# A change to a kernel

A Trainium2 kernel in raw Bass. Each change is traced through the code before it is run; then its result is given, and at the end why.

## The inputs

From the reference program:

~~~python
D_MODEL = 1024
BATCH = 1
SEQ = 1024
DEPTH = 2
DEC_BATCH = 8
DEC_SEQ = 4
PAST_LEN = 8192
PAGE_SIZE = 128
N_EVEN = (DEPTH + 1) // 2
N_ODD = DEPTH // 2
MLA_HEADS = 8
MLA_NOPE = 64
MLA_ROPE = 32
MLA_V = 64
MLA_Q_LORA = 384
MLA_KV_LORA = 256
MLA_WIDTH = MLA_HEADS * MLA_V
MLA_SCALE = (MLA_NOPE + MLA_ROPE) ** -0.5
ROPE_THETA = 10000.0
S5_GROUPS = 32
S5_GROUP_CH = 16
S5_STATE = 64
S5_WIDTH = S5_GROUPS * S5_GROUP_CH
NSA_HEADS = 16
NSA_KV_GROUPS = 2
NSA_REP = NSA_HEADS // NSA_KV_GROUPS
NSA_HEAD_DIM = 64
NSA_WIDTH = NSA_HEADS * NSA_HEAD_DIM
NSA_KV_WIDTH = NSA_KV_GROUPS * NSA_HEAD_DIM
NSA_BLOCK = 64
NSA_TOPK = 16
NSA_WINDOW = 512
NSA_QCHUNK = 64
NSA_SCALE = NSA_HEAD_DIM ** -0.5
FORCED_BONUS = float(NSA_REP + 1)
Q_BLOCK = 128
EPS = 1e-6
EVEN_SIZES = (MLA_Q_LORA, MLA_KV_LORA, MLA_ROPE, MLA_WIDTH, S5_WIDTH, S5_WIDTH)
EVEN_IN = sum(EVEN_SIZES)
ODD_SIZES = (NSA_WIDTH,) + (NSA_KV_WIDTH,) * 6 + (3 * NSA_HEADS, NSA_WIDTH)
ODD_IN = sum(ODD_SIZES)
~~~

The reference program's inputs, by name, type and shape:

~~~text
x_prompt: float32 [1, 1024, 1024]
x_sample: float32 [8, 4, 1024]
cache_mla: float32 [1, 640, 128, 288]
state_s5: float32 [1, 8, 32, 64, 2]
cache_nsa_kv: float32 [1, 640, 128, 4, 2, 64]
state_nsa_win: float32 [1, 8, 512, 2, 2, 64]
page_table: int32 [8, 64]
norm_even: float32 [1, 1024]
w_in_even: float32 [1, 1024, 2208]
mla_g_q: float32 [1, 384]
mla_g_kv: float32 [1, 256]
mla_w_uq: float32 [1, 384, 8, 96]
mla_w_uk: float32 [1, 256, 8, 64]
mla_w_uv: float32 [1, 256, 8, 64]
s5_lambda_re: float32 [1, 32, 64]
s5_lambda_im: float32 [1, 32, 64]
s5_log_dt: float32 [1, 32]
s5_b_re: float32 [1, 32, 64, 16]
s5_b_im: float32 [1, 32, 64, 16]
s5_c_re: float32 [1, 32, 16, 64]
s5_c_im: float32 [1, 32, 16, 64]
s5_d: float32 [1, 32, 16]
s5_w_glu: float32 [1, 512, 512]
s5_b_glu: float32 [1, 512]
w_out_even: float32 [1, 1024, 1024]
norm_odd: float32 [1, 1024]
w_in_odd: float32 [1, 1024, 2864]
nsa_pe_k: float32 [1, 64, 64]
nsa_pe_v: float32 [1, 64, 64]
nsa_phi1_k: float32 [1, 4096, 64]
nsa_phi2_k: float32 [1, 64, 64]
nsa_phi1_v: float32 [1, 4096, 64]
nsa_phi2_v: float32 [1, 64, 64]
w_out_odd: float32 [1, 1024, 1024]
norm_final: float32 [1024]
~~~

## The kernel

This version passes the check below. Parts that the changes do not touch are left out, as marked.

~~~python
from contextlib import ExitStack
import numpy as np
import concourse.bass as bass
import concourse.mybir as mybir
F32 = mybir.dt.float32
I32 = mybir.dt.int32
ALU = mybir.AluOpType
ACT = mybir.ActivationFunctionType
AX = mybir.AxisListType.X
ds = bass.ds
P = 128
D_MODEL, SEQ, DB, DT = 1024, 1024, 8, 4
NS = DB * DT
NTOK = SEQ + NS
NTILE = SEQ // P
KD = D_MODEL // P
PAST, PAGE = 8192, 128
NPAGE = PAST // PAGE
POOL = (DB * NPAGE * 5 + 3) // 4
EPS = 1e-6
NEG = -1e30
MH, NOPE, ROPE, MV = 8, 64, 32, 64
QL, KVL = 384, 256
ROW = KVL + ROPE
# ... lines 25 to 33 left out
NH, NG, HD = 16, 2, 64
# ... lines 35 to 37 left out
KVW = NG * HD
# ... lines 39 to 41 left out
BLK, WIN = 64, 512
# ... lines 43 to 45 left out
        self.engine, self.sem, self.n = engine, sem, 0
# ... lines 47 to 70 left out
class TilePrep:
    def __init__(self, nc, c, S, x, h, hT, st, g):
        self.nc, self.c, self.S, self.x, self.h, self.hT, self.st, self.g = nc, c, S, x, h, hT, st, g
# ... lines 74 to 76 left out
        nc, S, st = self.nc, self.S, self.st
# ... lines 78 to 82 left out
        nc, S, st = self.nc, self.S, self.st
# ... lines 84 to 89 left out
    def turn(self, pe, n):
        nc, S = self.nc, self.S
        pe.wait_ge(S["rs"], 2)
        for k in range(KD):
            t = nc.tensor.transpose(self.c["bank"][:, k // 4, (k % 4) * n:(k % 4 + 1) * n], self.h[:n, k * P:(k + 1) * P], self.c["ident"][:n, :n])
        t.then_inc(S["T"], 1)
    def turned(self, dve, n):
        nc, S = self.nc, self.S
        dve.wait_ge(S["T"], 1)
        for b in range(2):
            nc.vector.tensor_tensor(self.hT[:, 4 * b:4 * b + 4, :n], self.c["bank"][:, b, :4 * n].rearrange("p (k t) -> p k t", k=4),
                                    self.g[:, 4 * b:4 * b + 4].unsqueeze(2).broadcast_to((P, 4, n)), ALU.mult).then_inc(S["hT"], 1)
    def alone(self, n, src):
        nc, S = self.nc, self.S
# ... lines 104 to 122 left out
        def sb(name, shape):
            return ctx.enter_context(nc.sbuf_tensor(name, shape, F32))
# ... lines 125 to 133 left out
        rows = sb("ev_rows", [P, ROW])
# ... lines 135 to 140 left out
        S = {n: cleared(nc, ctx, "ev_s_" + n) for n in names}
        bank = c["bank"]
# ... lines 143 to 200 left out
                        t = nc.tensor.transpose(bank[:, 7, k * n:(k + 1) * n], cqn[:n, k * P:(k + 1) * P], c["ident"][:n, :n])
                    pe.wait_ge(S["rows"], 1)
                    for k in range(2):
                        t = nc.tensor.transpose(bank[:, 2, k * n:(k + 1) * n], rows[:n, k * P:(k + 1) * P], c["ident"][:n, :n])
                    t = nc.tensor.transpose(bank[:QD, 2, 2 * n:3 * n], rows[:n, ROW - QD:ROW], c["ident"][:n, :n])
# ... lines 206 to 254 left out
    bank = c["bank"]
# ... lines 256 to 284 left out
                t = nc.tensor.transpose(pT_ps[:, b * P:(b + 1) * P], p[:, u % 2, b * P:(b + 1) * P], c["ident"][:])
# ... lines 286 to 351 left out
def mla_prompt(nc, a, d, c, act_t):
    cqT, ckvT, krT, oa, qlat, qrope = (act_t[k] for k in ("cqT", "ckvT", "krT", "oa", "qlat", "qrope"))
    bank = c["bank"]
    with ExitStack() as ctx:
        ctx.callback(nc.all_engine_barrier)
        def sb(name, shape):
            return ctx.enter_context(nc.sbuf_tensor(name, shape, F32))
# ... lines 359 to 369 left out
        S = {n: cleared(nc, ctx, "mp_s_" + n) for n in ["tab", "w", "pre", "ev"] + ATT_SEMS}
        half = ROPE // 2
# ... lines 372 to 377 left out
        with nc.Fori(0, MH) as h:
            with nc.Block() as block:
# ... lines 380 to 387 left out
                parts = ((0, 512), (512, 512), (SEQ, NS))
# ... lines 389 to 400 left out
                        t = nc.tensor.transpose(bank[:NOPE, 7, k * P:(k + 1) * P], wk[:, k, :], c["ident"][:])
# ... lines 402 to 419 left out
                        nc.vector.tensor_tensor(qT[NOPE:QD, t0:t0 + n], rt[NOPE:QD, 0, :n], rt[NOPE:QD, 1, :n], ALU.add).then_inc(S["ev"], 1)
                        dve.wait_ge(S["ev"], j + 1)
                    dve.wait_ge(S["pre"], 4)
                    nc.vector.tensor_copy(v[:].rearrange("p i e -> p (i e)"), bank[:, 6, :]).then_inc(S["ev"], 1)
                    nc.vector.tensor_copy(wkT[:].rearrange("p k e -> p (k e)"), bank[:NOPE, 7, 0:2 * P]).then_inc(S["ev"], 1)
# ... lines 425 to 439 left out
def mla_sample(nc, a, d, c, act_t):
    ckvT, krT, oa, qlat, qrope = (act_t[k] for k in ("ckvT", "krT", "oa", "qlat", "qrope"))
    bank = c["bank"]
    NQ = MH * DT
    GP = 4
    NG4 = NPAGE // GP
    with ExitStack() as ctx:
        ctx.callback(nc.all_engine_barrier)
        def sb(name, shape):
            return ctx.enter_context(nc.sbuf_tensor(name, shape, F32))
        pg = sb("ms_pg", [P, NPAGE, ROW])
# ... lines 451 to 470 left out
        S = {n: cleared(nc, ctx, "ms_s_" + n) for n in names}
        s_group = [cleared(nc, ctx, f"ms_s_group{i}") for i in range(NG4)]
        def load_group(eng, b, gi):
            pages = [eng.value_load(c["pages"][0:1, ds(b * NPAGE + GP * gi + j, 1)], min_val=0, max_val=POOL - 1) for j in range(GP)]
# ... lines 475 to 501 left out
        with nc.Fori(0, DB) as b:
            with nc.Block() as block:
# ... lines 504 to 528 left out
                def _(pe):
                    def turn(gi):
                        pe.wait_ge(s_group[gi], 16 * GP)
                        if gi >= 2:
                            pe.wait_ge(S["kT"], 2 * (gi - 1))
                            pe.wait_ge(S["kR"], gi - 1)
                        for j in range(GP):
                            for k in range(2):
                                nc.tensor.transpose(bank[:, 3 * (gi % 2) + k, j * P:(j + 1) * P], pg[:, GP * gi + j, k * P:(k + 1) * P], c["ident"][:])
                            t = nc.tensor.transpose(bank[:QD, 3 * (gi % 2) + 2, j * P:(j + 1) * P], pg[:, GP * gi + j, ROW - QD:ROW], c["ident"][:])
                        t.then_inc(S["tr"], 1)
# ... lines 540 to 564 left out
                            t = nc.tensor.transpose(bank[:, 1 + gi % 2, j * NQ:(j + 1) * NQ], s[:, (GP * gi + j) * P:(GP * gi + j + 1) * P], c["ident"][:NQ, :NQ])
                        t.then_inc(S["pt"], 1)
                    pe.wait_ge(S["exp"], 1)
                    nc.tensor.transpose(bank[:DT, 3, 0:NQ], sn[:], c["ident"][:NQ, :NQ]).then_inc(S["pt"], 1)
# ... lines 569 to 582 left out
                        t = nc.tensor.transpose(bank[:, 5, k * NQ:(k + 1) * NQ], ol[:, k * P:(k + 1) * P], c["ident"][:NQ, :NQ])
# ... lines 584 to 645 left out
def s5_matrices(nc, a, d, c, m):
    bank = c["bank"]
    with ExitStack() as ctx:
        ctx.callback(nc.all_engine_barrier)
        def sb(name, shape):
            return ctx.enter_context(nc.sbuf_tensor(name, shape, F32))
# ... lines 652 to 679 left out
        s_zero = cleared(nc, ctx, "sm_s_zero")
# ... lines 681 to 686 left out
        with nc.Block() as block:
# ... lines 688 to 723 left out
                        t = nc.tensor.transpose(bank[:, 0, (2 * i + hf) * P:(2 * i + hf + 1) * P], c_in[:, i, hf, :], c["ident"][:])
# ... lines 725 to 728 left out
                        t = nc.tensor.transpose(bank[:, 4 * i + k // 4, (k % 4) * P:(k % 4 + 1) * P], xb[:, i, k].rearrange("p j q -> p (j q)"), c["ident"][:])
# ... lines 730 to 742 left out
            def _(dve):
# ... lines 744 to 754 left out
                turn = 6.283185307179586
# ... lines 756 to 821 left out
    bank = c["bank"]
# ... lines 823 to 827 left out
        def sb(name, shape):
            return ctx.enter_context(nc.sbuf_tensor(name, shape, F32))
# ... lines 830 to 839 left out
        S = {n: cleared(nc, ctx, "sp_s_" + n) for n in names}
        for hf in range(2):
# ... lines 842 to 925 left out
def s5_sample(nc, a, d, c, m, hlast):
    bank = c["bank"]
    out, binT, toep = m["out"], m["binT"], m["toep"]
    LO = P - DT * SC
    with ExitStack() as ctx:
        ctx.callback(nc.all_engine_barrier)
        def sb(name, shape):
            return ctx.enter_context(nc.sbuf_tensor(name, shape, F32))
# ... lines 934 to 942 left out
        S = {n: cleared(nc, ctx, "ss_s_" + n) for n in names}
        with nc.Block() as block:
# ... lines 945 to 960 left out
                    x = nc.tensor.transpose(bank[:, 0, i * P:(i + 1) * P], st_in[:, :, i], c["ident"][:])
# ... lines 962 to 975 left out
                    nc.tensor.transpose(bank[:, 4, i * P:(i + 1) * P], hl[:, i].rearrange("p b k -> p (b k)"), c["ident"][:])
                    x = nc.tensor.transpose(bank[:NPAIR, 5, i * P:(i + 1) * P], hlast[:, i, :], c["ident"][:])
# ... lines 978 to 985 left out
            def _(dve):
# ... lines 987 to 990 left out
                for i in range(2):
                    V.tensor_copy(h0[:, i], bank[:, 0, i * P:(i + 1) * P].rearrange("p (b k) -> p k b", b=DB)).then_inc(S["h0"], 1)
# ... lines 993 to 999 left out
                for i in range(2):
                    V.tensor_tensor(hl[:, i].rearrange("p b k -> p k b"), t[:, 2 * i], bank[:, 2 + i, 0:NPAIR * DB].rearrange("p (k b) -> p k b", b=DB), ALU.add).then_inc(S["hl"], 1)
# ... lines 1002 to 1004 left out
def even_output(nc, a, d, c, act_t):
    zaT, zbT, oa = act_t["zaT"], act_t["zbT"], act_t["oa"]
    bank = c["bank"]
    with ExitStack() as ctx:
        ctx.callback(nc.all_engine_barrier)
        def sb(name, shape):
            return ctx.enter_context(nc.sbuf_tensor(name, shape, F32))
# ... lines 1012 to 1023 left out
        S = {n: cleared(nc, ctx, "eo_s_" + n) for n in names}
# ... lines 1025 to 1031 left out
        for j, n in ((0, 512), (1, 512), (2, NS)):
            with nc.Block() as block:
# ... lines 1034 to 1051 left out
                def _(act):
                    for e in range(4):
                        act.wait_ge(S["mm"], e + 1)
                        if e >= 2:
                            act.wait_ge(S["dv"], 2 * (e - 1))
                        nc.scalar.activation(sg[:, e % 2, :n], bank[:, e, :n], ACT.Sigmoid, bias=bg[:, e:e + 1]).then_inc(S["sg"], 1)
# ... lines 1058 to 1070 left out
        def iteration(after=None, now=None, before=None):
            with nc.Block() as block:
# ... lines 1073 to 1093 left out
                                t = nc.tensor.transpose(bank[:, 0, k * n:(k + 1) * n], sg[:n, 0, k * P:(k + 1) * P], c["ident"][:n, :n])
                            t.then_inc(S["T"], 1)
                @block.scalar
                def _(act):
                    if after:
                        n, tok0, i = after[:3]
                        nc.scalar.activation(sg[:n, 0, :], oa[:n, ds(i, 1), :].rearrange("p i e -> p (i e)"), ACT.Copy).then_inc(S["T"], 1)
                        if now:
                            act.wait_ge(S["o"], 2)
                        nc.scalar.activation(mixb[:, :, :n], zbT[:, :, ds(tok0, n)], ACT.Copy).then_inc(S["mix"], 1)
                @block.vector
                def _(dve):
                    if now:
# ... lines 1107 to 1110 left out
                        for hf in range(2):
                            dve.wait_ge(S["o"], hf + 1)
                            cols = slice(hf * 512, (hf + 1) * 512)
                            nc.vector.tensor_tensor(x1[:n, cols], bank[:n, 1 + hf, :], x[:n, cols], ALU.add).then_inc(S["x1"], 1)
# ... lines 1115 to 1122 left out
        iteration(after=prompt(0))
        iteration(after=prompt(1), now=prompt(0))
        with nc.Fori(1, NTILE - 1) as i:
            iteration(after=(P, (i + 1) * P, i + 1), now=prompt(i), before=(P, (i - 1) * P, i - 1))
        iteration(after=sample, now=prompt(NTILE - 1), before=prompt(NTILE - 2))
        iteration(now=sample, before=prompt(NTILE - 1))
        iteration(before=sample)
def odd_projection(nc, a, d, c, o):
    kv, ksT, kwT, gate, kTs = (o[k] for k in ("kv", "ksT", "kwT", "gate", "kTs"))
    bank = c["bank"]
    chunks = ((0, 512), (512, 6 * KVW + 3 * NH), (6 * KVW + 3 * NH, 6 * KVW + 3 * NH + 512), (6 * KVW + 3 * NH + 512, ODD_TOK))
    with ExitStack() as ctx:
        ctx.callback(nc.all_engine_barrier)
        def sb(name, shape):
            return ctx.enter_context(nc.sbuf_tensor(name, shape, F32))
# ... lines 1138 to 1142 left out
        tk = sb("op_tk", [P, 6 * KVW])
# ... lines 1144 to 1147 left out
        names = ["x", "ss", "ms", "sd", "rs", "T", "hT", "tok", "q", "tk", "z", "qs", "T2", "kT", "st", "gate", "kv", "nt"]
        S = {n: cleared(nc, ctx, "op_s_" + n) for n in names}
        s_rows = cleared(nc, ctx, "op_s_rows")
        s_zero = cleared(nc, ctx, "op_s_zero")
        with nc.Block() as block:
            @block.vector
            def _(dve):
                for dst in (ksT, kwT):
                    nc.vector.memset(dst[HD:HQ], 0.0).then_inc(s_zero, 1)
            @block.sync
            def _(sp):
# ... lines 1159 to 1161 left out
                sp.wait_ge(s_zero, 2)
                for gg in range(NG):
                    sp.dma_start(ksT[HD:HD + 1, gg, :], a["c_kpos"]).then_inc(s_w, 16)
                    sp.dma_start(kwT[HD:HD + 1, gg, :], a["c_kpos"]).then_inc(s_w, 16)
                sp.wait_ge(s_w, 16 * (KD + 5))
        prep = TilePrep(nc, c, S, x, h, hT, st, g)
        def tile(n, tok0, i, prompt, following=None):
            with nc.Block() as block:
                @block.sync
                def _(sp):
                    if prompt:
                        prep.load(sp, P, following(sp))
                    else:
                        sp.dma_start(a["o_nsa_rows_prompt"][0, 0].rearrange("(i p) k g d -> p i (k g d)", p=P), kv[:, :, 0:512]).then_inc(s_rows, 16)
                        sp.dma_start(a["o_nsa_win_prompt"][0, 0].rearrange("(i p) k g d -> p i (k g d)", p=P), kv[:, NTILE - WIN // P:, 512:768]).then_inc(s_rows, 16)
# ... lines 1177 to 1181 left out
                    if not prompt:
                        sp.wait_ge(S["tk"], 2)
                        sp.dma_start(a["o_nsa_rows_sample"][0].rearrange("b t k g d -> (b t) (k g d)"), tk[:n, 0:512]).then_inc(s_rows, 16)
                        for b in range(DB):
                            sp.dma_start(a["o_nsa_win_sample"][0, b, WIN - DT:WIN].rearrange("t k g d -> t (k g d)"), tk[DT * b:DT * (b + 1), 512:768]).then_inc(s_rows, 16)
                        sp.wait_ge(s_rows, 16 * (DB + 3))
                @block.gpsimd
                def _(pool):
                    if prompt:
                        pool.wait_ge(S["tk"], 2)
                        nc.gpsimd.tensor_copy(kv[:, ds(i, 1), :].rearrange("p i c -> p (i c)"), tk[:]).then_inc(S["kv"], 1)
                @block.scalar
                def _(act):
# ... lines 1195 to 1199 left out
                    for j in range(2):
                        act.wait_ge(S["tok"], 3 + j)
                        nc.scalar.activation(zs[:n, 512 * j:512 * (j + 1)], bank[:n, 4 + j, :], ACT.Silu).then_inc(S["z"], 1)
                @block.tensor
                def _(pe):
# ... lines 1205 to 1208 left out
                    if prompt:
                        prep.turn(pe, P)
# ... lines 1211 to 1216 left out
                    if prompt:
                        for j in range(4):
                            lo = (2 * KVW if j < 2 else 4 * KVW) + (j % 2) * HD
                            t = nc.tensor.transpose(bank[:HD, 2, j * n:(j + 1) * n], tk[:n, lo:lo + HD], c["ident"][:n, :n])
                    else:
                        for j in range(2):
                            t = nc.tensor.transpose(bank[:, 2, j * n:(j + 1) * n], tk[:n, (2 + 2 * j) * KVW:(3 + 2 * j) * KVW], c["ident"][:n, :n])
# ... lines 1224 to 1228 left out
                        prep.norm(dve, P)
                    dve.wait_ge(S["tok"], 1)
                    V.tensor_copy(tk[:n, 0:512], bank[:n, 2, :]).then_inc(S["tk"], 1)
                    dve.wait_ge(S["tok"], 2)
                    V.tensor_copy(tk[:n, 512:768], bank[:n, 3, 0:256]).then_inc(S["tk"], 1)
                    for j in range(2):
                        dve.wait_ge(S["q"], j + 1)
                        V.tensor_scalar(qS[:, 4 * j:4 * j + 4, :n], bank[:, 6 + j, :4 * n].rearrange("p (e t) -> p e t", e=4), NSA_SCALE, None, ALU.mult).then_inc(S["qs"], 1)
                    if prompt:
                        prep.turned(dve, P)
                    dve.wait_ge(S["T2"], 1)
                    if prompt:
                        for j, dst in enumerate((ksT, kwT)):
                            V.tensor_copy(dst[:HD, :, ds(tok0, n)], bank[:HD, 2, 2 * j * n:2 * (j + 1) * n].rearrange("p (g t) -> p g t", g=2)).then_inc(S["kT"], 1)
                    else:
                        V.tensor_copy(kTs[:].rearrange("p j t -> p (j t)"), bank[:, 2, 0:2 * n]).then_inc(S["kT"], 1)
        prep.alone(P, d["x1"][0:P, :])
        with nc.Fori(0, NTILE) as i:
            tile(P, i * P, i, True, lambda sp: d["x1"][ds(sp.snap((i + 1) % NTILE) * P, P), :])
            next_iteration(nc, S.values())
        prep.alone(NS, d["x1"][SEQ:NTOK, :])
        tile(NS, SEQ, NTILE, False)
def compress(nc, a, d, c, o):
# ... lines 1252 to 1257 stand in the diff
            return ctx.enter_context(nc.sbuf_tensor(name, shape, F32))
# ... lines 1259 to 1286 stand in the diff
            def _(pool):
                nc.gpsimd.memset(phi[BLK:, :, :, 0:HD], 0.0).then_inc(s_zero, 1)
            def load_weights(eng, half):
                rows = slice(half * BLK, (half + 1) * BLK)
                for kind, (p1, p2, pe) in enumerate((("nsa_phi1_k", "nsa_phi2_k", "nsa_pe_k"), ("nsa_phi1_v", "nsa_phi2_v", "nsa_pe_v"))):
                    eng.dma_start(phi[rows, kind, :, half * HD:(half + 1) * HD], a[p1][0].rearrange("(r x) m -> r x m", x=HD)).then_inc(s_w, 16)
                    eng.dma_start(phi2[rows, kind, :], a[p2][0]).then_inc(s_w, 16)
                    eng.dma_start(pe_sb[rows, kind, :], a[pe][0]).then_inc(s_w, 16)
# ... lines 1295 to 1327 stand in the diff
                    t = nc.tensor.transpose(bank[:2 * NTILE, 6, gg * HD:(gg + 1) * HD], vT[:, gg, :], c["ident"][:HD, :HD])
                t.then_inc(S["out"], 1)
# ... lines 1330 to 1342 stand in the diff
        with nc.Fori(0, DB) as b:
# ... lines 1344 to 1391 stand in the diff
            next_iteration(nc, [*S.values(), *s_half[1]])
        with nc.Block() as block:
            @block.sync
            def _(sp):
                for queue in range(2):
                    sp.wait_ge(s_half[0][queue], 16 * QP)
def nsa_prompt(nc, a, d, c, o):
    kv, ksT, kwT, gate, kcp, vcp, oall = (o[k] for k in ("kv", "ksT", "kwT", "gate", "kcp", "vcp", "oall"))
    bank = c["bank"]
    NC = 2 * NTILE
    with ExitStack() as ctx:
        ctx.callback(nc.all_engine_barrier)
        def sb(name, shape):
            return ctx.enter_context(nc.sbuf_tensor(name, shape, F32))
        qT = sb("np_q", [P, SEQ])
        gh = sb("np_gh", [P, 3, NTILE])
        cmask = sb("np_cmask", [P, NTILE, NC])
        sc = sb("np_sc", [P, NTILE, NC])
        cm = sb("np_cm", [P, 3, NTILE])
        pcT = sb("np_pcT", [P, SEQ])
        coef = sb("np_coef", [P, 2])
        buf = {"p": sb("np_p", [P, 2, SEQ]), "pT": sb("np_pT", [P, 2, SEQ]), "nmax": sb("np_nmax", [P, 2]),
# ... lines 1414 to 1416 left out
        s_zero = cleared(nc, ctx, "np_s_zero")
        S = {n: cleared(nc, ctx, "np_s_" + n) for n in ["q", "cs", "cx", "ce", "cp", "ct", "ctt", "cv"] + ATT_SEMS}
        with nc.Block() as block:
            @block.sync
            def _(sp):
                sp.dma_start(cmask[:], a["c_cmask"]).then_inc(s_tab, 16)
                sp.wait_ge(s_zero, 2)
                for gg in range(NG):
                    sp.dma_start(kcp[HD:HD + 1, gg, :], a["c_cpos"]).then_inc(s_tab, 16)
# ... lines 1426 to 1429 left out
            def _(dve):
                nc.vector.memset(qT[HD:HQ], 0.0).then_inc(s_zero, 1)
                nc.vector.memset(kcp[HD:HQ], 0.0).then_inc(s_zero, 1)
                nc.vector.memset(pcT[:], 0.0).then_inc(s_zero, 1)
                dve.wait_ge(s_zero, 3)
        for gg in range(NG):
            with nc.Fori(gg * NR, (gg + 1) * NR) as h:
                with nc.Block() as block:
# ... lines 1438 to 1441 left out
                    def pe_before(pe):
                        pe.wait_ge(S["q"], 32)
                        for i in range(NTILE):
                            t = nc.tensor.matmul(bank[:, 7, i * NC:(i + 1) * NC], qT[:HQ, i * P:(i + 1) * P], kcp[:HQ, gg, :], start=True, stop=True)
# ... lines 1446 to 1448 left out
                    def cmp_max(dve, link):
                        V = nc.vector
                        dve.wait_ge(S["cs"], 1)
                        link(V.tensor_tensor(sc[:], bank[:, 7, 0:NTILE * NC].rearrange("p (i n) -> p i n", i=NTILE), cmask[:], ALU.add))
                        link(V.tensor_reduce(cm[:, 0], sc[:], AX, ALU.max))
                        link(V.tensor_scalar(cm[:, 0], cm[:, 0], -1e20, None, ALU.max))
                        V.tensor_tensor(sc[:], sc[:], cm[:, 0].unsqueeze(2).broadcast_to((P, NTILE, NC)), ALU.subtract).then_inc(S["cx"], 1)
# ... lines 1456 to 1458 left out
                    def cmp_norm(dve, link):
# ... lines 1460 to 1465 left out
                        V.tensor_tensor(sc[:], sc[:], cm[:, 2].unsqueeze(2).broadcast_to((P, NTILE, NC)), ALU.mult).then_inc(S["cp"], 1)
                    def cmp_turn(half):
                        def f(pe):
                            pe.wait_ge(S["cp"], 1)
                            if half:
                                pe.wait_ge(S["ctt"], 1)
                            for i in range(4):
                                t = nc.tensor.transpose(bank[:NC, 7, i * P:(i + 1) * P], sc[:, 4 * half + i, :], c["ident"][:])
                            t.then_inc(S["ct"], 1)
                        return f
                    def cmp_turned(half):
                        def f(dve, link):
                            dve.wait_ge(S["ct"], half + 1)
                            nc.vector.tensor_copy(pcT[:NC, half * 512:(half + 1) * 512], bank[:NC, 7, :]).then_inc(S["ctt"], 1)
                        return f
                    def cmp_values(pe):
                        pe.wait_ge(S["ctt"], 2)
                        for i in range(NTILE):
                            for lo in range(0, P, HD):
                                t = nc.tensor.matmul(bank[lo:lo + HD, 7, i * HD:(i + 1) * HD], pcT[:, i * P + lo:i * P + lo + HD], vcp[:, gg * HD:(gg + 1) * HD], start=True, stop=True)
# ... lines 1486 to 1502 left out
                    for i in range(NTILE):
                        units.append({"q0": i * P, "nblk": i + 1, "kT": ksT[:HQ, gg, :], "masks": [(i * P, c["causal"][:])], "finish": finish(i, 1),
                                      "v": lambda b: kv[:, b, 3 * KVW + gg * HD:3 * KVW + (gg + 1) * HD]})
                    for i in range(NTILE):
                        b0 = max(0, i - WIN // P)
                        masks = [((i - b0) * P, c["causal"][:])] + ([(0, c["winlow"][:])] if i >= WIN // P else [])
                        units.append({"q0": i * P, "nblk": i - b0 + 1, "kT": kwT[:HQ, gg, b0 * P:], "masks": masks, "finish": finish(i, 2),
                                      "v": lambda b, b0=b0: kv[:, b0 + b, 5 * KVW + gg * HD:5 * KVW + (gg + 1) * HD]})
# ... lines 1511 to 1517 left out
def nsa_sample(nc, a, d, c, o):
    kTs, kcT, vc = (o[k] for k in ("kTs", "kcT", "vc"))
    bank = c["bank"]
    NQ = NH * DT
    GP = 4
# ... lines 1523 to 1527 left out
    with ExitStack() as ctx:
        ctx.callback(nc.all_engine_barrier)
        def sb(name, shape):
            return ctx.enter_context(nc.sbuf_tensor(name, shape, F32))
        qall = sb("ns_qall", [P, NR, NS])
        q = sb("ns_q", [P, NQ])
        pg = sb("ns_pg", [P, NPAGE, 2 * KVW])
# ... lines 1535 to 1546 left out
        same = sb("ns_same", [NQ, NQ])
# ... lines 1548 to 1565 left out
        s_zero = cleared(nc, ctx, "ns_s_zero")
        names = ["q", "new", "cs", "cx", "ce", "pc", "pcT", "imp", "sel", "co", "tr", "kT", "sc", "s", "mx", "exp", "pt", "pT", "pv", "ob", "st", "dv",
                 "wt", "wk", "ws", "wx", "we", "wp", "wpT", "wo", "nk", "sb"]
        S = {n: cleared(nc, ctx, "ns_s_" + n) for n in names}
        s_group = [cleared(nc, ctx, f"ns_s_group{i}") for i in range(NG4)]
        def load_group(eng, b, gi, js=range(GP)):
            pages = [eng.value_load(c["pages"][0:1, ds(b * NPAGE + GP * gi + j, 1)], min_val=0, max_val=POOL - 1) for j in js]
            for j, page in zip(js, pages):
                eng.dma_start(pg[:, GP * gi + j, :], a["cache_nsa_kv"][0, ds(page, 1)].rearrange("a p k g d -> (a p) (k g d)")[:, 2 * KVW:4 * KVW]).then_inc(s_group[gi], 16)
# ... lines 1575 to 1577 left out
        def load_next(eng, b, queue):
            nxt = eng.snap((b + 1) % DB)
            for gi in range(queue, AHEAD, 2):
                eng.wait_ge(S["pv"], gi + 1)
                eng.sem_clear(s_group[gi])
                load_group(eng, nxt, gi)
        with nc.Block() as block:
            @block.scalar
            def _(act):
# ... lines 1587 to 1589 left out
                for gg in range(NG):
                    act.dma_start(qall[gg * HD:(gg + 1) * HD], d["qT"].rearrange("(g r x) t -> g x r t", g=NG, x=HD)[gg][:, :, SEQ:NTOK]).then_inc(s_w, 16)
# ... lines 1592 to 1599 left out
            def _(dve):
                nc.vector.memset(q[:], 0.0).then_inc(s_zero, 1)
                dve.wait_ge(s_zero, 1)
        with nc.Fori(0, DB) as b:
            with nc.Block() as block:
                @block.sync
                def _(sp):
                    sp.dma_start(win[:], a["state_nsa_win"][0, ds(b, 1)].rearrange("b (i p) k g d -> p (b i) (k g d)", p=P)).then_inc(S["new"], 16)
                    sp.dma_start(vnew[:, 0, :], a["o_nsa_rows_sample"][0, ds(b, 1)].rearrange("b t k g d -> (b t) (k g d)")[:, 3 * KVW:4 * KVW]).then_inc(S["new"], 16)
                    sp.dma_start(vnew[:, 1, :], a["o_nsa_win_sample"][0, ds(b, 1), WIN - DT:WIN].rearrange("b t k g d -> (b t) (k g d)")[:, KVW:2 * KVW]).then_inc(S["new"], 16)
# ... lines 1610 to 1612 left out
                def _(pool):
                    pool.wait_ge(S["sel"], 1)
                    for gi in range(NG4):
                        pool.wait_ge(S["s"], gi + 1)
                        cols = s[:, gi * 512:(gi + 1) * 512].rearrange("p (n k) -> p n k", k=BLK)
                        nc.gpsimd.tensor_tensor(cols, cols, selb[:, gi * 8:(gi + 1) * 8].unsqueeze(2).broadcast_to((NQ, 512 // BLK, BLK)), ALU.add).then_inc(S["sb"], 1)
                @block.scalar
                def _(act):
                    act.wait_ge(S["cx"], 1)
                    nc.scalar.activation(pc[:], pc[:], ACT.Exp, bias=st[:, 0:1], accum_out=st[:, 1:2]).then_inc(S["ce"], 1)
                    def keys(gi):
                        act.wait_ge(S["tr"], gi + 1)
                        if gi >= 2:
                            act.wait_ge(S["sc"], gi - 1)
                        nc.scalar.activation(kT[:, gi % 2, :], bank[:, gi % 2, :], ACT.Copy).then_inc(S["kT"], 1)
                    keys(0)
                    act.wait_ge(S["wx"], 1)
                    nc.scalar.activation(sw[:], sw[:], ACT.Exp, bias=wmax[:, 2:3], accum_out=wden[:, 0:1]).then_inc(S["we"], 1)
                    nc.scalar.activation(sn[:, 1], sn[:, 1], ACT.Exp, bias=wmax[:, 2:3], accum_out=wden[:, 1:2]).then_inc(S["we"], 1)
# ... lines 1632 to 1637 left out
                    nc.scalar.activation(sn[:, 0], sn[:, 0], ACT.Exp, bias=st[:, 4:5], accum_out=gden[:, NG4:NG4 + 1]).then_inc(S["exp"], 1)
                    for gi in range(NG4):
                        cols = slice(gi * 512, (gi + 1) * 512)
                        nc.scalar.activation(s[:, cols], s[:, cols], ACT.Exp, bias=st[:, 4:5], accum_out=gden[:, gi:gi + 1]).then_inc(S["exp"], 1)
# ... lines 1642 to 1646 left out
                def _(pe):
                    ident = c["ident"]
# ... lines 1649 to 1653 left out
                    def turn(gi):
                        pe.wait_ge(s_group[gi], 16 * GP)
                        if gi >= 2:
                            pe.wait_ge(S["kT"], gi - 1)
                        for j in range(GP):
                            t = nc.tensor.transpose(bank[:, gi % 2, j * P:(j + 1) * P], pg[:, GP * gi + j, 0:KVW], ident[:])
                        t.then_inc(S["tr"], 1)
# ... lines 1661 to 1679 left out
                    for gi in range(1, NG4):
# ... lines 1681 to 1683 left out
                        if gi == SIDE:
# ... lines 1685 to 1691 left out
                            nc.tensor.transpose(bank[:DT, 6, 256:256 + NQ], sn[:, 1], ident[:NQ, :NQ]).then_inc(S["wp"], 1)
# ... lines 1693 to 1695 left out
                            nc.tensor.matmul(bank[:NQ, 7, 0:KVW], pnT[:, 1, :], vnew[:, 1, :], start=False, stop=True).then_inc(S["wo"], 1)
# ... lines 1697 to 1704 left out
                    nc.tensor.transpose(bank[:DT, 6, 0:NQ], sn[:, 0], ident[:NQ, :NQ]).then_inc(S["pt"], 1)
# ... lines 1706 to 1717 left out
                def _(dve):
                    link = Chain(dve, S["dv"])
                    V = nc.vector
                    def output(branch, b_ix, r, col=0):
                        for gg in range(NG):
                            rows = slice(gg * NQ // 2, (gg + 1) * NQ // 2)
                            V.tensor_scalar(ob[rows, branch, :], bank[rows, b_ix, col + gg * HD:col + (gg + 1) * HD], r[rows], None, ALU.mult).then_inc(S["ob"], 1)
                    for gg in range(NG):
                        rows = slice(gg * HD, (gg + 1) * HD)
                        V.tensor_copy(q[rows, gg * NQ // 2:(gg + 1) * NQ // 2].rearrange("p (r t) -> p r t", t=DT), qall[rows, :, ds(b * DT, DT)]).then_inc(S["q"], 1)
# ... lines 1728 to 1802 left out
def odd_output(nc, a, d, c, o):
    gate, oall = o["gate"], o["oall"]
    bank = c["bank"]
    with ExitStack() as ctx:
        ctx.callback(nc.all_engine_barrier)
        def sb(name, shape):
            return ctx.enter_context(nc.sbuf_tensor(name, shape, F32))
# ... lines 1810 to 1822 left out
        S = {n: cleared(nc, ctx, "oo_s_" + n) for n in names}
# ... lines 1824 to 1842 left out
                t = nc.tensor.transpose(bank[:, k // 4, (k % 4) * n:(k % 4 + 1) * n], m[:n, k * P:(k + 1) * P], c["ident"][:n, :n])
# ... lines 1844 to 1855 left out
        def main_add(dve, n):
            dve.wait_ge(S["x"], 16)
            for hf in range(2):
                dve.wait_ge(S["mm"], hf + 1)
                cols = slice(hf * 512, (hf + 1) * 512)
# ... lines 1861 to 1876 left out
        def iteration(after=None, now=None, before=None):
# ... lines 1878 to 1923 left out
        iteration(after=(P, 0, prompt_rows(0)))
        iteration(after=(P, P, prompt_rows(1)), now=(P, 0))
        with nc.Fori(1, NTILE - 1) as i:
            iteration(after=(P, (i + 1) * P, prompt_rows(i + 1)), now=(P, i * P), before=(P, prompt_out(i - 1)))
        iteration(after=(NS, SEQ, sample_rows), now=(P, (NTILE - 1) * P), before=(P, prompt_out(NTILE - 2)))
        iteration(now=(NS, SEQ), before=(P, prompt_out(NTILE - 1)))
        iteration(before=(NS, lambda sp: a["o_y_sample"].rearrange("b t d -> (b t) d")))
def build(nc, a):
# ... lines 1932 to 1941 left out
    with ExitStack() as ctx:
        def sb(name, shape, dt=F32):
            return ctx.enter_context(nc.sbuf_tensor(name, shape, dt))
        c = {"ident": sb("ident", [P, P]), "causal": sb("causal", [P, P]), "winlow": sb("winlow", [P, P]),
             "pages": sb("pages", [1, DB * NPAGE], I32),
             "bank": ctx.enter_context(nc.psum_tensor("bank", [P, 8, 512], F32))}
        load_constants(nc, a, c)
        with ExitStack() as even:
            def ev(name, shape):
# ... lines 1951 to 1968 left out
        with ExitStack() as odd:
# ... lines 1970 to 1973 left out
            with ExitStack() as keys:
# ... lines 1975 to 1980 left out
                o["oall"] = odd.enter_context(nc.sbuf_tensor("oall", [P, NTILE, NW], F32, side="right"))
# ... lines 1982 to 1984 left out
def constants():
# ... lines 1986 to 1988 left out
    half = ROPE // 2
# ... lines 1990 to 1993 left out
    step = np.arange(DT)
# ... lines 1995 to 2045 left out
~~~

## The check

Each version is built for the chip and then run in the instruction-level simulator with its race detector on. The run must end, and the outputs must be finite and agree with the reference within bounds. A version can fail by a data race, a semaphore race, a deadlock, NaN or inf, wrong values, a read of memory that it has not written, or a refusal by the build. The simulator fills memory that was never written with NaN and refuses most reads of bytes that still belong to an earlier tile.

## Change 1, to the kernel above

~~~diff
--- before.py
+++ after.py
@@ -1252,6 +1252,7 @@
     kv, kcT, vc, kcp, vcp = (o[k] for k in ("kv", "kcT", "vc", "kcp", "vcp"))
     bank = c["bank"]
     HP = NPAGE // 2
+    NC = 2 * NTILE
     with ExitStack() as ctx:
         ctx.callback(nc.all_engine_barrier)
         def sb(name, shape):
@@ -1259,28 +1260,33 @@
         phi = sb("cm_phi", [P, 2, HD, P])
         phi2 = sb("cm_phi2", [P, 2, HD])
         pe_sb = sb("cm_pe", [P, 2, HD])
-        bias = sb("cm_bias", [P, 2])
-        pg = sb("cm_pg", [P, 2, HP, 2 * KVW])
-        hid = sb("cm_hid", [P, 2, 2 * HP])
+        bias = sb("cm_bias", [HD, P])
+        ones = sb("cm_ones", [HD, 2 * HP])
+        pg = sb("cm_pg", [P, 2, 2, HP, KVW])
+        hid = sb("cm_hid", [P, 2, P])
+        hidT = sb("cm_hidT", [P, 2, 2, 2 * HP])
         vT = sb("cm_vT", [HD, NG, 2 * NTILE])
         s_w = cleared(nc, ctx, "cm_s_w")
         s_zero = cleared(nc, ctx, "cm_s_zero")
-        names = ["acc", "hid", "out", "ev", "dv"]
+        names = ["acc", "hid", "tr", "hidT", "out", "ev", "dv"]
         S = {n: cleared(nc, ctx, "cm_s_" + n) for n in names}
         s_half = [[cleared(nc, ctx, f"cm_s_half{i}{j}") for j in range(2)] for i in range(2)]
         QP = HP // 2
         UN = 4
-        def load_half(eng, queue, b, hf):
+        def load_half(eng, kind, queue, b, hf):
             for j in range(queue * QP, (queue + 1) * QP, UN):
-                pages = [eng.value_load(c["pages"][0:1, ds(b * NPAGE + hf * HP + j + i, 1)], min_val=0, max_val=POOL - 1) for i in range(UN)]
+                _, pages = nc.values_load_multi_w_load_instructions(c["pages"][0:1, ds(b * NPAGE + hf * HP + j, UN)], engines=[kind], min_val=0, max_val=POOL - 1)
                 for i, page in enumerate(pages):
-                    eng.dma_start(pg[:, hf, j + i, :],
-                                  a["cache_nsa_kv"][0, ds(page, 1)].rearrange("a p k g d -> (a p) (k g d)")[:, 0:2 * KVW]).then_inc(s_half[hf][queue], 16)
-        def hidden(kind, n, rhs):
-            for half in range(2):
-                cols = slice(half * HD, (half + 1) * HD)
-                for x in range(HD):
-                    t = nc.tensor.matmul(bank[cols, kind, 0:n], phi[:, kind, x, cols], rhs(x), start=x == 0, stop=x == HD - 1)
+                    eng.dma_start(pg[:, hf, :, j + i, :],
+                                  a["cache_nsa_kv"][0, ds(page, 1)].rearrange("a p k g d -> (a p) k (g d)")[:, 0:2, :]).then_inc(s_half[hf][queue], 16)
+        SP, AC = mybir.EngineType.SP, mybir.EngineType.Activation
+        def hidden(out, n, step, parts, cols):
+            for m in range(parts):
+                kind = 2 * m // parts
+                nc.tensor.matmul(out[m * step:m * step + n], ones[kind * 32:kind * 32 + 1, 0:n], bias[kind * 32:kind * 32 + 1, :], start=True, stop=False)
+            for x in range(HD):
+                for m in range(parts):
+                    t = nc.tensor.matmul(out[m * step:m * step + n], cols(m, x), phi[:, 2 * m // parts, x, :], start=False, stop=x == HD - 1)
             return t
         with nc.Block() as block:
             @block.gpsimd
@@ -1295,33 +1301,36 @@
             @block.sync
             def _(sp):
                 load_weights(sp, 0)
-                load_half(sp, 0, 0, 0)
+                load_half(sp, SP, 0, 0, 0)
             @block.scalar
             def _(act):
                 load_weights(act, 1)
-                load_half(act, 1, 0, 0)
+                load_half(act, AC, 1, 0, 0)
                 act.wait_ge(S["acc"], 1)
-                nc.scalar.activation(bias[:, 0:1], bank[:, 0, 0:1], ACT.Copy).then_inc(S["hid"], 1)
-                nc.scalar.activation(bias[:, 1:2], bank[:, 1, 0:1], ACT.Copy).then_inc(S["hid"], 1)
-                act.wait_ge(S["acc"], 3)
-                act.wait_ge(S["hid"], 2)
                 for kind in range(2):
-                    nc.scalar.activation(hid[:, kind, 0:2 * NTILE], bank[:, kind, 0:2 * NTILE], ACT.Silu, bias=bias[:, kind:kind + 1]).then_inc(S["hid"], 1)
+                    nc.scalar.activation(bias[kind * 32:kind * 32 + 1, :], bank[kind * 32:kind * 32 + 1, 0, 0:P], ACT.Copy).then_inc(S["hid"], 1)
+                act.wait_ge(S["acc"], 2)
+                for m in range(4):
+                    nc.scalar.activation(hid[32 * m:32 * m + NTILE, 0, :], bank[32 * m:32 * m + NTILE, 1, 0:P], ACT.Silu).then_inc(S["hid"], 1)
             @block.tensor
             def _(pe):
                 pe.wait_ge(s_w, 16 * 12)
-                pe.wait_ge(s_zero, 2)
-                for kind in range(2):
-                    t = hidden(kind, 1, lambda x: pe_sb[:, kind, x:x + 1])
+                pe.wait_ge(s_zero, 3)
+                for x in range(HD):
+                    for kind in range(2):
+                        t = nc.tensor.matmul(bank[kind * 32:kind * 32 + 1, 0, 0:P], pe_sb[:, kind, x:x + 1], phi[:, kind, x, :], start=x == 0, stop=x == HD - 1)
                 t.then_inc(S["acc"], 1)
                 pe.wait_ge(S["hid"], 2)
-                for kind in range(2):
-                    hidden(kind, 2 * NTILE, lambda x: kv[:, :, kind * KVW:(kind + 1) * KVW].rearrange("p i (g x) -> p i g x", g=NG)[:, :, :, x]).then_inc(S["acc"], 1)
-                pe.wait_ge(S["hid"], 4)
+                hidden(bank[:, 1, 0:P], NTILE, 32, 4, lambda m, x: kv[:, :, m * HD + x]).then_inc(S["acc"], 1)
+                pe.wait_ge(S["hid"], 6)
+                for m in range(4):
+                    t = nc.tensor.transpose(bank[:, 2, m * NTILE:(m + 1) * NTILE], hid[32 * m:32 * m + NTILE, 0, :], c["ident"][32 * m:32 * m + NTILE, 32 * m:32 * m + NTILE])
+                t.then_inc(S["tr"], 1)
+                pe.wait_ge(S["hidT"], 1)
                 for kind in range(2):
                     for half in range(2):
                         rows = slice(half * HD, (half + 1) * HD)
-                        t = nc.tensor.matmul(bank[:HD, 4 + half, kind * 2 * NTILE:(kind + 1) * 2 * NTILE], phi2[rows, kind, :], hid[rows, kind, 0:2 * NTILE], start=True, stop=True)
+                        t = nc.tensor.matmul(bank[:HD, 4 + half, kind * NC:(kind + 1) * NC], phi2[rows, kind, :], hidT[rows, 0, kind, 0:NC], start=True, stop=True)
                 t.then_inc(S["out"], 1)
                 pe.wait_ge(S["ev"], 4)
                 for gg in range(NG):
@@ -1330,13 +1339,16 @@
             @block.vector
             def _(dve):
                 nc.vector.memset(phi[:BLK, :, :, HD:], 0.0).then_inc(s_zero, 1)
+                nc.vector.memset(ones[:], 1.0).then_inc(s_zero, 1)
                 nc.vector.memset(vcp[:], 0.0).then_inc(S["dv"], 1)
                 dve.wait_ge(S["dv"], 1)
+                dve.wait_ge(S["tr"], 1)
+                nc.vector.tensor_copy(hidT[:, 0, :, 0:NC], bank[:, 2, 0:2 * NC].rearrange("p (k n) -> p k n", k=2)).then_inc(S["hidT"], 1)
                 dve.wait_ge(S["out"], 1)
                 for half in range(2):
                     for kind, dst in ((0, kcp[:HD]), (1, vT[:])):
                         nc.vector.tensor_copy(dst[:, :, half * NTILE:(half + 1) * NTILE],
-                                              bank[:HD, 4 + half, kind * 2 * NTILE:(kind + 1) * 2 * NTILE].rearrange("p (i g) -> p g i", g=NG)).then_inc(S["ev"], 1)
+                                              bank[:HD, 4 + half, kind * 2 * NTILE:(kind + 1) * 2 * NTILE].rearrange("p (g i) -> p g i", g=NG)).then_inc(S["ev"], 1)
                 dve.wait_ge(S["out"], 2)
                 nc.vector.tensor_copy(vcp[:2 * NTILE], bank[:2 * NTILE, 6, 0:NG * HD]).then_inc(S["ev"], 1)
         next_iteration(nc, S.values())
@@ -1344,48 +1356,50 @@
             with nc.Block() as block:
                 @block.sync
                 def _(sp):
-                    load_half(sp, 0, b, 1)
-                    sp.wait_ge(S["acc"], 2)
+                    load_half(sp, SP, 0, b, 1)
+                    sp.wait_ge(S["acc"], 1)
                     sp.sem_clear(s_half[0][0])
-                    load_half(sp, 0, sp.snap((b + 1) % DB), 0)
+                    load_half(sp, SP, 0, sp.snap((b + 1) % DB), 0)
                 @block.scalar
                 def _(act):
-                    load_half(act, 1, b, 1)
+                    load_half(act, AC, 1, b, 1)
                     for hf in range(2):
-                        for kind in range(2):
-                            act.wait_ge(S["acc"], 2 * hf + kind + 1)
-                            if hf:
-                                act.wait_ge(S["out"], kind + 1)
-                            nc.scalar.activation(hid[:, kind, :], bank[:, kind, 0:2 * HP], ACT.Silu, bias=bias[:, kind:kind + 1]).then_inc(S["hid"], 1)
+                        act.wait_ge(S["acc"], hf + 1)
+                        nc.scalar.activation(hid[:, hf, :], bank[:, hf, 0:P], ACT.Silu).then_inc(S["hid"], 1)
                         if hf == 0:
                             act.sem_clear(s_half[0][1])
-                            load_half(act, 1, act.snap((b + 1) % DB), 0)
+                            load_half(act, AC, 1, act.snap((b + 1) % DB), 0)
                 @block.tensor
                 def _(pe):
+                    def turn(hf):
+                        pe.wait_ge(S["hid"], hf + 1)
+                        nc.tensor.transpose(bank[:, 2 + hf, 0:P], hid[:, hf, :], c["ident"][:]).then_inc(S["tr"], 1)
                     def products(hf):
+                        pe.wait_ge(S["hidT"], hf + 1)
                         for kind in range(2):
-                            pe.wait_ge(S["hid"], 2 * hf + kind + 1)
                             for half in range(2):
                                 rows = slice(half * HD, (half + 1) * HD)
                                 for gg in range(NG):
-                                    cols = hid[rows, kind, :].rearrange("p (j g) -> p g j", g=NG)[:, gg, :]
+                                    cols = hidT[rows, hf, kind, :].rearrange("p (j g) -> p g j", g=NG)[:, gg, :]
                                     if kind == 0:
                                         t = nc.tensor.matmul(bank[gg * HD:(gg + 1) * HD, 4 + half, hf * HP:(hf + 1) * HP], phi2[rows, 0, :], cols, start=True, stop=True)
                                     else:
                                         t = nc.tensor.matmul(bank[hf * HP:(hf + 1) * HP, 6 + half, gg * HD:(gg + 1) * HD], cols, phi2[rows, 1, :], start=True, stop=True)
-                            t.then_inc(S["out"], 1)
+                        t.then_inc(S["out"], 1)
                     for hf in range(2):
                         pe.wait_ge(s_half[hf][0], 16 * QP)
                         pe.wait_ge(s_half[hf][1], 16 * QP)
-                        for kind in range(2):
-                            if hf:
-                                pe.wait_ge(S["hid"], kind + 1)
-                            hidden(kind, 2 * HP, lambda x: pg[:, hf, :, kind * KVW:(kind + 1) * KVW].rearrange("p j (g x) -> p j g x", g=NG)[:, :, :, x]).then_inc(S["acc"], 1)
-                            if kind == 1:
-                                products(hf)
+                        hidden(bank[:, hf, 0:P], 2 * HP, 2 * HP, 2, lambda kind, x: pg[:, hf, kind].rearrange("p j (g x) -> p (j g) x", g=NG)[:, :, x]).then_inc(S["acc"], 1)
+                    turn(0)
+                    products(0)
+                    turn(1)
+                    products(1)
                 @block.vector
                 def _(dve):
-                    dve.wait_ge(S["out"], 4)
+                    for hf in range(2):
+                        dve.wait_ge(S["tr"], hf + 1)
+                        nc.vector.tensor_copy(hidT[:, hf].rearrange("p k n -> p (k n)"), bank[:, 2 + hf, 0:P]).then_inc(S["hidT"], 1)
+                    dve.wait_ge(S["out"], 2)
                     for half in range(2):
                         nc.vector.tensor_copy(kcT[:, ds(b, 1), half * NPAGE:(half + 1) * NPAGE].rearrange("p b j -> p (b j)"), bank[:, 4 + half, 0:NPAGE]).then_inc(S["ev"], 1)
                         nc.vector.tensor_copy(vc[:, ds(b, 1), half, :].rearrange("p b c -> p (b c)"), bank[:NPAGE, 6 + half, 0:KVW]).then_inc(S["ev"], 1)
~~~

### Trace

1. Hunks in order.
   - `NC = 2 * NTILE` is added in `compress`.
   - `bias` becomes [64, 128], `ones` [64, 64] is new, `pg` becomes [P, 2, 2, 32, 128], `hid` becomes [P, 2, 128], and `hidT` [P, 2, 2, 64] is new. Semaphores `tr` and `hidT` are added.
   - `load_half` takes an engine type, loads four page numbers in one call and stores K and V in separate planes.
   - `hidden` now makes the data stationary and `phi` moving, and seeds each group with a K=1 bias matmul.
   - The prompt block uses banks 0, 1, 2, 4, 5 and 6, with `hid` rows at 0/32/64/96.
   - The vector block adds `memset(ones)`, a `hidT` copy and a `(g i)` view.
   - The loop uses banks 0 and 1 for hidden, 2 and 3 for transposes and 4 to 7 for products, with new counts.

2. Space. `bias` adds 504 bytes per partition, `ones` 256, `hid` 512 and `hidT` 1024. `pg` stays at 2·2·32·128·4 = 65536 bytes. Growth is about 2.3 KB and the rest of the total is partly left out, so no refusal follows.

3. `load_half`. The source view is `(a p) k (g d)` cut to `0:2`, shape [128, 2, 128]. The destination `pg[:, hf, :, j + i, :]` is also [128, 2, 128], with partitions in dim 0. For queue 0, j runs 0, 4, 8, 12 and for queue 1, 16 to 28. Each queue issues 16 DMAs, so each semaphore reaches 256 = 16·QP, which matches the PE waits. The page numbers come from the same places as before. How the multi-value load is built is not visible in these lines.

4. Does bias reach the right rows? PE writes `bank[kind * 32:kind * 32 + 1, 0, 0:P]`, rows 0 and 32, from `pe_sb[:, kind, x:x + 1]` and `phi[:, kind, x, :]`. Each column half of `phi` is nonzero only in its own row half, so the row holds both halves' bias. The interleaved groups start in quadrants 0 and 1, so neither `first_mm` clears the other. ACT copies both rows to `bias` and brings `hid` to 2. PE waits for 2 before reading them.

5. Is `ones` written first? The increments on `s_zero` are one on gpsimd and two on vector, total 3, and `pe.wait_ge(s_zero, 3)` needs all of them. Closed.

6. Prompt `hidden`, parts=4, step=32. m=0 and 1 give kind 0; m=2 and 3 give kind 1. m=0 reads `kv[:, :, x]`; m=3 reads columns 192+x, which is V of group 1. The outputs are eight partitions at 0, 32, 64, 96 in bank 1, each in its own quadrant. The bias starts there and 64 matmuls add to it. Stationary [128, 8] and moving [128, 128] give [8, 128]. The K=1 operands both start at row 0 or both at row 32. `acc` becomes 2 and ACT takes `hid` from 2 to 6, matching `wait_ge(S["hid"], 6)`. ACT reads only the written eight rows of each quadrant.

7. Prompt transposes:
   `nc.tensor.transpose(bank[:, 2, m * NTILE:(m + 1) * NTILE], hid[32 * m:32 * m + NTILE, 0, :], c["ident"][32 * m:32 * m + NTILE, 32 * m:32 * m + NTILE])`.
   For m=0 the input is rows 0..7 and the output columns 0..7; for m=1 rows 32..39 and columns 8..15; for m=3 rows 96..103 and columns 24..31. Every output covers all 128 partitions of bank 2. Values and identity blocks are right: column kind·16 + gg·8 + i is what `p (k n) -> p k n` and later `p (g i) -> p g i` expect.

8. Are these four writes safe against each other? Each contracts K=8 at a different start partition, so they occupy row tiles 0, 32, 64 and 96. The TensorE page of the Trainium skill says that matmuls in distinct row groups run concurrently, starting about 4 ns apart. The PSUM page says different row tiles may not access one bank at the same time, software must order them, and two such writes of one tiling mode into one bank × quadrant raise the collision at four or more fp32 columns. Here all four quadrants are shared and each write has eight fp32 columns. No wait stands between m=0 and m=1; the only increment, `tr`, is on the last. Disjoint columns do not help, because the rule is by bank and quadrant. Program order on TensorE orders completion but does not prevent overlap across row tiles. The suspicion stays open as a fault.

9. A comparison with the product matmuls: their row halves 0..63 and 64..127 go to `4 + half` and `6 + half`, so those row tiles are kept in separate banks. The new transposes have no such separation. The bias seeds use row tiles 0 and 32 in one bank but in different quadrants, a weaker case.

10. Prompt tail. DVE waits `tr` ≥ 1, copies 32 columns to `hidT[:, 0, :, 0:16]`, and PE waits `hidT` ≥ 1. Products write banks 4 and 5, `out` is 1, four copies make `ev` 4, then `out` is 2. No cycle.

11. Loop, b=0. PE finishes bank 0 (`acc` 1), then bank 1 (`acc` 2). SP clears `s_half[0][0]` after `acc` ≥ 1; both PE half-0 waits and all reads of `pg[:, 0]` precede that increment. ACT clears its own after the same wait. ACT reads bank 0 while PE writes bank 1, which are different banks. `hid` 1 allows `turn(0)` into bank 2, `tr` 1 allows the DVE copy, and `hidT` 1 allows `products(0)`. The second pass uses bank 3 and counts 2, 2, 2, and `out` ends at 2, which DVE awaits. Trips b=3 and b=7 repeat this; at b=7 the snap gives page table 0, and the final waits take 256 per queue. The reset of the counts between trips rests on `next_iteration`, whose body is left out.

12. Loop values. `pg[:, hf, kind]` as `p (j g) x` has a uniform 64-element step, 64 columns. The output is rows kind·64 + 2j + g. The full K=128 transpose puts these in columns kind·64 + n, and the `(j g)` view in `products` selects each group correctly.

13. Weighing. Values, counts, shapes and first writes hold. The one fault is step 8: four unordered row-tile writes into bank 2, met in the prompt block before the page loop. It would appear as a PSUM bank conflict, provided the detector models row tiles within one engine. If it does not, the version would likely pass. The forecast leans towards the conflict.

Verdict before the run: it fails with a data race (chance of passing: 47 in 100).

### Result

The version failed with a data race.

~~~text
PsumBankConflict: PSUM bank conflict (core 0): PE WRITE(bank) and the earlier PE WRITE(bank) both use PSUM bank 2, partitions 0-31, and nothing orders them: the earlier instruction is PE instruction #7475 and engine PE is only synchronized with PE instructions through #7474. PSUM collision: two Tensor Engine matmuls from different row tiles (stationary operands at SBUF partitions 0 and 32, tiling mode 32x128) write the same PSUM bank quadrant (partitions 0-127 and 0-127) without ordering. The PE array runs different row tiles of one tiling mode concurrently; on trn2 this is NRT error 1004 (PSUM_COLLISION) at 4 or more fp32 columns per matmul and silently wrong sums at 1-2 columns.
Prior Instruction I-7937 :  PE Matmult wait:S[cm_s_hid]>=6 out=[dt.float32@bank_set+1024:[[4096, 128], [1, 8]]] in=[dt.float32@ident_set:[[128, 8], [1, 8]], dt.float32@cm_hid_set:[[256, 8], [1, 128]]] start_tensor_calc=True stop_tensor_calc=True is_transpose=True tile_size=(32, 128) tile_position=(0, 0) 
Current Instruction I-7938 :  PE Matmult out=[dt.float32@bank_set+1032:[[4096, 128], [1, 8]]] in=[dt.float32@ident_set+4128:[[128, 8], [1, 8]], dt.float32@cm_hid_set+8192:[[256, 8], [1, 128]]] start_tensor_calc=True stop_tensor_calc=True is_transpose=True tile_size=(32, 128) tile_position=(32, 0) 
~~~

## Trying a fix

Step 8 found it: I-7937 and I-7938 are transposes m=0 and m=1, row tiles 0 and 32 at bank 2 byte offsets 1024 and 1032. Each successor needs its predecessor's completion, and DVE must then count four. Banks 0 and 1 keep row tiles in separate quadrants.

~~~diff
--- before.py
+++ after.py
@@ -1325,6 +1325,7 @@
                 pe.wait_ge(S["hid"], 6)
                 for m in range(4):
-                    t = nc.tensor.transpose(bank[:, 2, m * NTILE:(m + 1) * NTILE], hid[32 * m:32 * m + NTILE, 0, :], c["ident"][32 * m:32 * m + NTILE, 32 * m:32 * m + NTILE])
-                t.then_inc(S["tr"], 1)
+                    if m:
+                        pe.wait_ge(S["tr"], m)
+                    nc.tensor.transpose(bank[:, 2, m * NTILE:(m + 1) * NTILE], hid[32 * m:32 * m + NTILE, 0, :], c["ident"][32 * m:32 * m + NTILE, 32 * m:32 * m + NTILE]).then_inc(S["tr"], 1)
                 pe.wait_ge(S["hidT"], 1)
                 for kind in range(2):
@@ -1343,5 +1344,5 @@
                 nc.vector.memset(vcp[:], 0.0).then_inc(S["dv"], 1)
                 dve.wait_ge(S["dv"], 1)
-                dve.wait_ge(S["tr"], 1)
+                dve.wait_ge(S["tr"], 4)
                 nc.vector.tensor_copy(hidT[:, 0, :, 0:NC], bank[:, 2, 0:2 * NC].rearrange("p (k n) -> p k n", k=2)).then_inc(S["hidT"], 1)
                 dve.wait_ge(S["out"], 1)
~~~

Waits for 1, 2 and 3 on `tr` order each transpose after the one before, so no two row tiles meet in bank 2. DVE waits for 4, the full count. PE waits only on its own earlier increments, so no cycle arises, and no space is added. `next_iteration(nc, S.values())` likely resets the count before the loop. The loop behind the first failure is untested; its counts balance, so passing is likely. Chance of passing: 85 in 100.

The patched version passed the check.

The run confirms that ordering the four transposes removes the conflict and that the page loop behind it passes; the patched version was not run on a chip. The patch cures the fault and gives up the overlap of the four transposes. One slip in the cause: "byte offsets 1024 and 1032" are fp32 element offsets, since each of two banks before bank 2 holds 512 elements. That `next_iteration` resets `tr` was a guess, marked likely.

## Why change 1 failed

The rule that decides the case stands in the message and in the PSUM page of the Trainium skill: different row tiles of one tiling mode may not write one bank × quadrant at once, and software must order them. The page reports the error at four or more fp32 columns and each of these transposes writes eight, so a run on a chip is at risk too. Before change 1 there were no transposes of `hid` at all, so nothing in these lines needed that order.

The trace in hindsight. The forecast was right, and step 8 decided it. The message confirms it for the first pair; the later pairs are likely the same, but no run reached them unordered. The result settles step 13's doubt: the detector does model row tiles within one engine. Step 9's weaker case, bias seeds from row tiles 0 and 32 into different quadrants, stays in the patched version, so the check accepts it. Step 11's reset of the counts between trips rested on the left-out body of `next_iteration`, and step 3's multi-value load on unprinted code; the patched version keeps both and passes. The chance of 47 was cautious once step 8 had found the different row tiles, the shared bank and quadrants, and the missing wait.

To carry over. When a change adds several small-K transposes or matmuls whose operands start at different 32-partition offsets, check which bank and quadrants each one writes. Writes from different row tiles of one tiling mode to a shared bank × quadrant need an order between them, even for disjoint columns.
